# A change to a kernel

A Trainium2 kernel in Tile. Each change is traced through the code before it is run; then its result is given, and at the end why.

## The inputs

From the reference program:

~~~python
D_MODEL = 1024
BATCH = 1
SEQ = 128
DEPTH = 2
DEC_BATCH = 1
DEC_SEQ = 1024
PAST_LEN = 256
GRID_W = 64
N_EVEN = (DEPTH + 1) // 2
N_ODD = DEPTH // 2
DA_HEADS = 4
DA_QK = 64
DA_V = 2 * DA_QK
DA_WIDTH = DA_HEADS * DA_V
S5_WIDTH = D_MODEL - DA_WIDTH
S5_CH = 16
S5_GROUPS = S5_WIDTH // S5_CH
S5_STATE = 64
IN_WIDTH = 3 * DA_WIDTH + S5_WIDTH
POOL_WINDOWS = (2, 4, 8, 16)
POOL_GROUPS = len(POOL_WINDOWS)
POOL_CH = D_MODEL // POOL_GROUPS
FF_HIDDEN = 4 * D_MODEL
N_MOD = 6
ROPE_BASE = 10000.0
Q_BLOCK = 128
EPS = 1e-6
kernel_name = 'hybrid_diffattn_s5_pool_diffusion_step'
~~~

The reference program's inputs, by name, type and shape:

~~~text
x_prompt: float32 [1, 128, 1024]
x_sample: float32 [1, 1024, 1024]
cache_k: float32 [1, 1, 256, 4, 128]
cache_v: float32 [1, 1, 256, 4, 128]
state_s5: float32 [1, 1, 2, 32, 64, 2]
c: float32 [1, 1024]
c_ctx: float32 [1024]
mod_w: float32 [2, 1024, 6144]
mod_b: float32 [2, 6144]
norm_g: float32 [2, 2, 1024]
mix_w_in: float32 [1, 1024, 2048]
mix_w_out: float32 [1, 1024, 1024]
diff_lambda_qk: float32 [1, 4, 64]
diff_subln_g: float32 [1, 128]
s5_lambda_re: float32 [1, 2, 32, 64]
s5_lambda_im: float32 [1, 2, 32, 64]
s5_log_dt: float32 [1, 2, 32]
s5_b_re: float32 [1, 2, 32, 64, 16]
s5_b_im: float32 [1, 2, 32, 64, 16]
s5_c_re: float32 [1, 2, 32, 16, 64]
s5_c_im: float32 [1, 2, 32, 16, 64]
s5_d: float32 [1, 512]
s5_w_glu: float32 [1, 512, 512]
pool_w: float32 [1, 4, 256, 256]
pool_scale: float32 [1, 1024]
ff_w1: float32 [2, 1024, 4096]
ff_w2: float32 [2, 4096, 1024]
final_norm_g: float32 [1024]
~~~

## The kernel

This version passes the check below. Parts that the changes do not touch are left out, as marked.

~~~python
import math
import numpy as np
import concourse.bass as bass
import concourse.tile as tile
from concourse import mybir
from concourse.masks import make_identity
F32 = mybir.dt.float32
F32R = mybir.dt.float32r
I32 = mybir.dt.int32
AF = mybir.ActivationFunctionType
ALU = mybir.AluOpType
AX = mybir.AxisListType
PSUM = bass.MemoryType.PSUM
DRAM = bass.MemoryType.DRAM
D = 1024
KT = 8
TL, TX = 1024, 128
NTOK = TL + TX
NB = 3
BN = 384
BX = BN + 2
HEADS = 4
PAST = 256
KEYS = TL + PAST
G = 32
C8 = 8
NCL, NCX = TL // C8, TX // C8
CX0 = NCL + 2
UC = CX0 + NCX
NPS = 3 * G + 256 + 2 * KT
SLOTS = UC + 1
BBN = 512 + 4 * UC
FF = 4096
NFF = FF // 128
EPS = 1e-6
RB = 3
CV = 5
SC = lambda n: (0, 0) if n < 4 else (2, 2)
PIN = "TPVSA"
PINA = "T"
L0 = (3,)
MI = 4
CMB = "A"
SO = 1
FP = (range(8), range(8), ())
TS = 4
T0 = 1
TABV = (0,)
SH1 = 3
YV = (0,)
GF = (True, True)
SQV = ()
SQP = ()
LS = 4
NS = 22
KH = (0, 3)
KN = {5: 0, 32: 3}
NP = 2
NQ = 0
MODT = (0, 1, 2, 3, 4, 5, 10, 11)
MODV = ((24, 40),)
TB = 3
MB = 2
LAM_INIT = 0.8 - 0.6 * math.exp(-0.3 * 0)
WINDOWS = (2, 4, 8, 16)
MAGIC = 12582912.0
SEGS = [[(0, BN, 0)], [(0, BN, 0)], [(0, 256, 0), (256, BN, 1)]]
def build(nc, tc, a, o, probe=None):
    pinned = set()
    class Engine:
        def __init__(self, name, e):
            self.name, self.e = name, e
        def __getattr__(self, op):
            f = getattr(self.e, op)
            def call(*args, **kw):
                ins = f(*args, **kw)
                if self.name in pinned:
                    tc.keep_in_program_order(ins)
                return ins
            return call
    V, A, T, P, S_ = (Engine(n, e) for n, e in (("V", nc.vector), ("A", nc.scalar), ("T", nc.tensor),
# ... lines 82 to 84 left out
    def pr(name, ap):
        if probe is not None:
            probe(nc, name, ap)
    class Pool:
        def __init__(self, name, side=None, space=None, waits="tile"):
            kw = dict(name=name, bufs=1)
            if waits is not None:
                kw["reuse_waits"] = waits
            if space is not None:
                kw["space"] = space
            if side is not None:
                kw["side"] = side
            self.cm = tc.tile_pool(**kw)
            self.p = self.cm.__enter__()
        def __call__(self, shape, dt, name, bufs=1, tag=None):
            return self.p.tile(shape, dt, name=name, tag=tag or name, bufs=bufs)
        def close(self):
            self.cm.__exit__(None, None, None)
    def tt(e, out, x, y, op):
        return e.tensor_tensor(out, x, y, op=op)
    def stt(e, out, x, s, y, op0, op1):
        e.scalar_tensor_tensor(out, x, s, y, op0=op0, op1=op1)
# ... lines 107 to 115 left out
    K = Pool("consts", side="left")
    ident = K([128, 128], F32, "ident")
    make_identity(nc, ident)
    ones32 = K([128, 32], F32, "ones32")
    V.memset(ones32, 1.0)
    selbc = K([128, 128], F32, "selbc")
# ... lines 122 to 127 left out
    def part(n, pat=None, **kw):
        v = pk_[0][:, off[0]:off[0] + n]
        off[0] += n
        return v.rearrange(pat, **kw) if pat else v
# ... lines 132 to 141 left out
    modc = [K([128, 48, 2], F32, f"modc{l}") for l in range(2)]
    avec = [K([128, KT, 2], F32, f"avec{i}") for i in range(4)]
    gps = K([128, KT, 2], F32, "gps")
    W = Pool("W", side="left")
    turns = [0]
    def raw_tile(shape, dt=F32):
        turns[0] = (turns[0] + 1) % 3
        return W(shape, dt, "raw", bufs=2) if turns[0] else W(shape, dt, "raw1")
    WA = [Pool("WA", side="left")]
    WB = [2]
    GB = [2]
    YB = [3]
    H = Pool("H", side="left")
    UR = Pool("u", side="left")
    ar8, ai8, ar16, ai16 = (UR([128, 2, G], F32, nm) for nm in ("ar8", "ai8", "ar16", "ai16"))
    def u_tile():
        return UR([128, C8, UC], F32, "U", bufs=4)
    pmm = Pool("pmm", side="left", space=PSUM)
    psn = Pool("psn", side="left", space=PSUM)
    def bcast(ap, shape):
        return ap.to_broadcast(shape)
    def table_set(name):
        return nc.scalar.preload_act_table_set(name)
    table_set("silu_and_others")
    IT = Pool("inT", side="right")
    inT = IT([128, G, 2, 128], F32, "inT")
    S = Pool("s5p", side="right")
# ... lines 169 to 177 left out
    V.memset(csil[:, :, 2:32], 0.0)
    ms_tile = lambda: S([128, 512], F32, "ms", bufs=2)
    def mod_steps(layer, n, rawp=None, resp=None):
        gp = lambda shape, nm: psn(shape, F32, nm, bufs=GB[0], tag="g")
        pm = []
        raws = {}
        def load(k2):
            raws[k2] = (rawp or (lambda: raw_tile([128, 2, 512])))()
            dma(raws[k2], a["mod_w"][MODT.index(n), k2])
        def quarter(k2):
            if k2 == 0:
                pm.append(gp([128, 512], "pm"))
            if k2 not in raws:
                load(k2)
            raw = raws[k2]
            for j in range(2):
                k = 2 * k2 + j
                g = k % 4
                T.matmul(pm[0][32 * g:32 * g + 32], csil[:, k], raw[:, j], start=k < 4, stop=k >= 4,
                         tile_position=(0, 32 * g))
            if k2 == 3:
                pm.append(ms_tile())
                last_ms[0] = A.activation(pm[1], pm[0], AF.Copy)
        def result():
            ms = pm[1]
            p2 = resp() if resp else gp([128, 4, 2], "p2")
            for j in range(4):
                last_p2[0] = T.matmul(p2[:, j], ms[:, 128 * j:128 * j + 128], sel2, start=True, stop=True)
            tt(V, modc[layer][:, 4 * n:4 * n + 4], p2,
               modb[:, layer, 4 * n:4 * n + 4, None].to_broadcast([128, 4, 2]), ALU.add)
        return [lambda k2=k2: quarter(k2) for k2 in range(4)] + [result, load]
    def mod_chunk(layer, n, rawp=None):
        for f in mod_steps(layer, n, rawp)[:5]:
            f()
    def scale_vec(i):
        layer, half = divmod(i, 2)
        s = modc[layer][:, (3 * half + 1) * 8:(3 * half + 2) * 8]
        stt(V, avec[i], s, 1.0, ng[:, i, :, None].to_broadcast([128, KT, 2]), ALU.add, ALU.mult)
    last_bc = [None]
    last_p2 = [None]
    last_ms = [None]
    def norm_sums(xb, sq, s4, done=False):
        if not done:
            A.activation(s4, xb[0], AF.Square)
            for k in range(1, KT):
                A.activation(sq(k), xb[k], AF.Square)
                tt(V, s4, s4, sq(k, True), ALU.add)
            pb = psn([128, BN], F32, "npb", bufs=GB[0], tag="g")
            last_bc[0] = T.matmul(pb, selbc, s4, start=True, stop=True)
            return pb
        ps = psn([128, BN], F32, "nps", bufs=GB[0], tag="g")
        for k in range(KT):
            g = k % 4
            T.matmul(ps[32 * g:32 * g + 32], ones32, sq(k, True), start=k < 4, stop=k >= 4, tile_position=(0, 32 * g))
        A.activation(s4, ps, AF.Copy)
        pb = psn([128, BN], F32, "npb", bufs=GB[0], tag="g")
        last_bc[0] = T.matmul(pb, selbc, s4, start=True, stop=True)
        return pb
    def norm_root(pb, y, u):
        A.activation(y, pb, AF.Ln, bias=epsc)
        A.activation(y, y, AF.Exp, scale=-0.5)
        tt(V, u, y, y, ALU.mult)
        stt(V, u, pb, epsc, u, ALU.add, ALU.mult)
        V.tensor_scalar(u, u, -0.5, 1.5, op0=ALU.mult, op1=ALU.add)
        tt(V, y, y, u, ALU.mult)
        return y
    def sq_tile(more=False):
        last = []
        def sq(k, again=False):
            if not again:
                last[:] = [hid([128, BN], F32, ("ph", "pl")[k % 2]) if more else HP([128, BN], F32, "r", bufs=2)]
            return last[0]
        return sq
    def norm_stats(xb, more=False):
        pb = norm_sums(xb, sq_tile(more), HP([128, BN], F32, "s", bufs=2))
        return norm_root(pb, HP([128, BN], F32, "y", bufs=YB[0]), HP([128, BN], F32, "s", bufs=2))
    def gains(i, b, k0, xs, hi, lo):
        for k, (x_, h_, l_) in enumerate(zip(xs, hi, lo), k0):
            for s0, s1, r in SEGS[b]:
                g, xk = avec[i][:, k, r:r + 1], x_[:, s0:s1]
                act = A.activation(h_[:, s0:s1], xk, AF.Copy, scale=g)
                stt(V, l_[:, s0:s1], xk, g, h_[:, s0:s1], ALU.mult, ALU.subtract)
        return act
    def shift_columns(s, hi, lo):
        A.activation(hi[:, :, BN:BX], s, AF.Copy)
        tt(V, lo[:, :, BN:BX], s, hi[:, :, BN:BX], ALU.subtract)
    parts = lambda t: [t[:, k] for k in range(t.shape[1])]
    def weights(src, shape, scale=None, nm="w", nb=None, pool=None):
        return split(load_raw(src, shape), shape, scale, nm, nb, pool)
    def load_raw(src, shape):
        raw = raw_tile(shape)
        dma(raw, src)
        return raw
    def split(raw, shape, scale=None, nm="w", nb=None, pool=None):
        pool, nb = pool or WA[0], nb or WB[0]
        hi = pool(shape, F32R, nm + "h", bufs=nb)
        lo = pool(shape, F32R, nm + "l", bufs=nb)
        if scale is None:
            A.activation(hi, raw, AF.Copy)
            tt(V, lo, raw, hi, ALU.subtract)
        else:
            A.activation(hi, raw, AF.Copy, scale=scale)
            stt(V, lo, raw, scale, hi, ALU.mult, ALU.subtract)
        return hi, lo
    def mm3(p, w, x, nk, order=None):
        n = 0
        for k in order or range(nk):
            for wi, xi in ((0, 0), (0, 1), (1, 0)):
                last = T.matmul(p, w[wi][:, k], x[xi][k], start=n == 0, stop=n == 3 * nk - 1)
                n += 1
        return last
    hb, wu, ys = [], [], []
    xh = [H([128, 2, BX if 6 < i < 11 else BN], F32, f"x{i}") for i in range(12)]
    xs = [[xh[i][:, k, :BN] for i in range(4 * b, 4 * b + 4) for k in range(2)] for b in range(NB)]
    nraw = [0]
    def rawx():
        nraw[0] += 1
        if nraw[0] % (RB + MB) < MB:
            t = S([128, C8, UC], F32, "mraw", tag="usm", bufs=2)
            return t.rearrange("p s c -> p (s c)")[:, :1024].rearrange("p (j n) -> p j n", j=2)
        return raw_tile([128, 2, 512])
    def load_x(b, q):
        for i in range(4 * b, 4 * b + 4):
            q(xh[i][:, :, :BN], a["x"][b][:, 2 * (i % 4):2 * (i % 4) + 2])
    scratch = lambda: u_tile().rearrange("p s c -> p (s c)")[:, :BN]
    sqs = {}
    def squares_x(b, ks):
        if b not in sqs:
            sqs[b] = H([128, KT, BX if b else BN], F32, f"sq{b}", tag=f"hi{min(b + 1, 2)}")[:, :, :BN]
        for k in ks:
            if (b, k) in SQV:
                tt(V, sqs[b][:, k], xs[b][k], xs[b][k], ALU.mult)
            elif (b, k) in SQP:
                tt(P, sqs[b][:, k], xs[b][k], xs[b][k], ALU.mult)
            else:
                A.activation(sqs[b][:, k], xs[b][k], AF.Square)
    def sums(b):
        return norm_sums(xs[b], lambda k, again=False: sqs[b][:, k], scratch(), True)
    def root(b, pb):
        ys.append(norm_root(pb, H([128, BN], F32, f"y{b}"), scratch()))
    def split_x(b):
        hi, lo = H([128, KT, BX if b == 2 else BN], F32R, f"hi{b}"), []
        if b == 0:
            squares_x(b, range(2 * LS))
        for n in range(4 * b, 4 * b + 4):
            k = 2 * (n % 4)
            if b == 0 and k + 2 * LS < KT:
                squares_x(b, (k + 2 * LS, k + 2 * LS + 1))
            l_ = H([128, 2, BX if b == 2 else BN], F32R, f"lo{n}", tag=f"x{n - 1 if n else 12}")
            act = gains(0, b, k, xs[b][k:k + 2], parts(hi[:, k:k + 2]), parts(l_))
            if b == 2:
                shift_columns(modc[0][:, k:k + 2], hi[:, k:k + 2], l_)
            lo.extend(parts(l_))
        hb.append((parts(hi), lo))
        return act
    res = lambda: psA([128, 4, 128], F32, "pt", bufs=2)[:, :, :2]
    m2, m3 = mod_steps(0, 2, rawx, res), mod_steps(0, 3, rawx, res)
    for f in m2[:4]:
# ... lines 336 to 344 left out
    wr.append(load_raw(a["w_in"][1], [128, KT, 128]))
    wu.append(split(wr[0], [128, KT, 128]))
    with tc.issue_after(last_ms[0].ins):
        load_x(1, dma2)
    act = split_x(0)
    wu.append(split(wr[1], [128, KT, 128]))
    def expf(y, x, n):
        t = S([128, 36], F32, "ex_t")[:, :n]
# ... lines 353 to 356 left out
        V.tensor_scalar(k, t, 1.4426950408889634, MAGIC, op0=ALU.mult, op1=ALU.add)
# ... lines 358 to 361 left out
        V.tensor_scalar(p, r, cf[7], None, op0=ALU.mult)
        for i in (6, 5, 4, 3, 2, 1):
            stt(V, p, p, cf[i], r, ALU.add, ALU.mult)
        V.tensor_scalar(p, p, 1.0, None, op0=ALU.add)
        V.tensor_scalar(k, k, 127.0 + 8388608.0, None, op0=ALU.add)
        V.tensor_scalar(k.bitcast(I32), k.bitcast(I32), 23, None, op0=ALU.logical_shift_left)
# ... lines 368 to 390 left out
    V.tensor_scalar(kk, kk, MAGIC, None, op0=ALU.add)
# ... lines 392 to 407 left out
    tt(V, pw[:, :, 1], trig, mag[:, None, :].to_broadcast([128, 2, G]), ALU.mult)
    def cmul(e, ore, oim, xr, xi, yr, yi, tmp, neg_im=False):
        tt(e, ore, xr, yr, ALU.mult)
        tt(e, tmp, xi, yi, ALU.mult)
        tt(e, ore, ore, tmp, ALU.subtract)
        tt(e, oim, xr, yi, ALU.mult)
        tt(e, tmp, xi, yr, ALU.mult)
        tt(e, oim, oim, tmp, ALU.add)
# ... lines 416 to 474 left out
    def table(src, pwr, g0, n, x, tmp):
        sh = [128, n, C8, 16]
        q = lambda j: pwr[:, j, :, g0:g0 + n].rearrange("p s g -> p g s")[:, :, :, None].to_broadcast(sh)
        w = lambda j: src[j][:, g0:g0 + n, None, :].to_broadcast(sh)
        return x[:, 0], x[:, 1], tmp.rearrange("p (g s h) -> p g s h", g=n, s=C8), q, w
    def in_table(oc, after):
        g0 = 4 * oc
        xr, xi, tmp, q, w = table((bb[:, 0], bb[:, 1]), pin, g0, 4, S([128, 2, 4, C8, 16], F32, "in_ri", bufs=TB),
# ... lines 483 to 492 left out
    def project(w, b):
        p = pmm([128, BX], F32, "pmm", bufs=4)
        last = mm3(p[:, :BX if b == 2 else BN], w, hb[b], KT)
        if b == 2:
            cf = K([128, 2], F32, "pcf", bufs=2)
            A.activation(cf, p[:, BN:BX], AF.Copy)
            return p[:, :BN], last, cf
        return p[:, :BN], last
    U = [u_tile() for i in range(4)]
# ... lines 502 to 530 left out
    R = Pool("mix", side="left")
    ST = R([128, G, 2, SLOTS], F32, "ST").rearrange("p g r s -> p r g s")
    def carry(e, g0, n, m, t1, t2):
        k = UC // 2
        cur, nxt = ST[:, :, g0:g0 + n, 2 - m:2 - m + 2 * k - 1:2], ST[:, :, g0:g0 + n, 3 - m:3 - m + 2 * k - 1:2]
        sh = [128, 2, n, k]
        tt(e, t1, cur, ar8[:, :, g0:g0 + n, None].to_broadcast(sh), ALU.mult)
        tt(e, t2, cur[:, ::-1], ai8[:, :, g0:g0 + n, None].to_broadcast(sh), ALU.mult)
        tt(e, t1, t1, t2, ALU.add)
        tt(e, nxt, nxt, t1, ALU.add)
    wq = {}
    def proj_load(i):
        if i < 12:
            wq[i] = W([128, KT, 128], F32, "raw1")
            dma(wq[i], a["w_in"][4 + i])
    def proj_split(i):
        if i < 12:
            wq[i] = split(wq[i], [128, KT, 128], scale=0.125 if i % 3 == 0 else None)
# ... lines 549 to 574 left out
    RP = Pool("rope", side="right")
# ... lines 576 to 579 left out
    A.activation(ncim, ncim, AF.Copy, scale=-1.0)
# ... lines 581 to 584 left out
        def products():
            e = V if i in TABV else P
            tt(e, xr, q(0), w(0), ALU.mult)
            tt(e, tmp, q(1), w(1), ALU.mult)
            tt(e, xr, xr, tmp, ALU.add)
            tt(e, xi, q(0), w(1), ALU.mult)
            tt(e, tmp, q(1), w(0), ALU.mult)
            tt(e, xi, xi, tmp, ALU.subtract)
# ... lines 593 to 641 left out
    psn = Pool("psn", side="left", space=PSUM)
    GB[0] = 3
    late = [None]
    def finish(f):
        if late[0]:
            late[0]()
        late[0] = f
    def keys_in(h):
        kk_ = H([128, 2, PAST], F32R, "chl", tag="x11") if h in KH else rp([128, 2, PAST], F32R, "chl")
        raw = kk_.bitcast(F32)[:, 1]
        dma(raw, a["cache_k"][h])
        def last():
            A.activation(kk_[:, 0], raw, AF.Copy)
            tt(V, kk_[:, 1], raw, kk_[:, 0], ALU.subtract)
            dma(kS[h].rearrange("i x m r c -> (x m r) i c")[:, :, TL:KEYS], kk_.bitcast(F32))
        finish(last)
    step = [0]
    def scan(n):
        for _ in range(n):
            if step[0] < NCL // 2:
                scan_step(step[0])
                step[0] += 1
    def unscaled(b, p, cf, z):
        tt(V, z, p, ys[b], ALU.mult)
        scan(SC(n)[0])
        for s0, s1, q in SEGS[b]:
            A.activation(z[:, s0:s1], z[:, s0:s1], AF.Identity, bias=cf[:, q:q + 1])
    def qk_block(h, kind, b, p, cf, mid):
# ... lines 670 to 679 left out
        scan(SC(n)[1])
        def last():
            hl = zz
            if kind == 1 and b == 2:
# ... lines 684 to 698 left out
    def v_block(h, b, p, cf, mid):
# ... lines 700 to 703 left out
        scan(SC(n)[1])
        def last():
            if b == 2:
                dma(o["nv"][h], z[:, 256:384])
            pt = pvt([128, 3, 128], F32, "pvt", bufs=1)
            for j in range(3):
                T.transpose(pt[:, j], z[:, 128 * j:128 * j + 128], ident)
            A.activation(vv, pt, AF.Copy)
            if b < 2:
                dma(vS[h][:, 3 * b:3 * b + 3], vv)
            else:
                dma(vS[h][:, 6:8], vv[:, 0:2])
                dma(vS[h][:, 10:11], vv[:, 2:3])
        finish(last)
    def out_tiles(oc):
        if oc % 2 == 0:
            m = UR([128, BBN], F32, "mE", tag="bb")
            ori = S3([128, 2, 4, 128], F32, "ori", tag="craw")
            return (ori[:, 0], ori[:, 1]), m[:, :512].rearrange("p (g x) -> p g x", g=4), (
                UR([128, 2, 2, UC], F32, "E", tag="pout"), m[:, 512:].rearrange("p (r g c) -> p r g c", r=2, g=2))
        ori = [S3([128, 4, 128], F32, nm, tag="in_ri", bufs=2) for nm in ("orr", "oii")]
        return ori, S3([128, 4, 128], F32, "mt"), [W([128, 2, 2, UC], F32, "E", tag="raw", bufs=2) for _ in range(2)]
    def out_load(oc, ori, mt):
        g0 = 4 * oc
        for r, x in enumerate(ori):
            dma(x, oS[r, g0:g0 + 4].rearrange("g p m -> p g m"))
        dma(mt, mS[g0:g0 + 4].rearrange("g s h x -> (s h) g x"))
    def out_states(oc, g2, E):
        gg = 4 * oc + 2 * g2
        A.activation(E[0:64], ST[0:64, :, gg:gg + 2, 0:UC], AF.Copy)
        A.activation(E[64:128, :, :, 0:NCL], ST[64:128, :, gg:gg + 2, 0:NCL][:, :, :, ::-1], AF.Copy)
        A.activation(E[64:128, :, :, CX0:UC], ST[64:128, :, gg:gg + 2, CX0:UC][:, :, :, ::-1], AF.Copy)
        V.memset(E[64:128, :, :, NCL:CX0], 0.0)
# ... lines 737 to 751 left out
    def load_head(h):
        Q = [HB([128, NTOK], F32R, f"Q{m}", bufs=2) for m in range(2)]
# ... lines 754 to 758 left out
        def rows(t, r0, src):
            for x in range(2):
                dma(t[r0 + 32 * x:r0 + 32 * x + 32].bitcast(F32), src[x])
# ... lines 762 to 775 left out
    def mod_load(j):
        i, j = divmod(j, 4)
        if i < 4:
            if j == 0:
                mods[i] = mod_steps(0, MODT[4 + i], mraw)
            mods[i][5](j)
    def before(n):
# ... lines 783 to 793 left out
        if 0 <= oc < 8:
            out_products(oc, *outs.pop(oc))
    def after(n):
        i, k = divmod(n, 3)
        for m in range(G // 2):
            if tab_at(m) == n:
                tabs[m] = s5_table(m)
                tabs[m][0]()
        oc = n - NS
        if 0 <= oc < 8:
            assert step[0] >= NCL // 2
            ori, mt, E = outs[oc] = out_tiles(oc)
            out_load(oc, ori, mt)
    def post(n):
        oc = n + 1 - NS
        if 0 <= oc < 8:
            assert step[0] >= NCL // 2
            for g2 in range(2):
                carry(V, 4 * oc + 2 * g2, 2, 2, *(RP([128, 2, 2, UC // 2], F32, nm) for nm in ("sc1", "sc2")))
        oc = n - NS
        if 0 <= oc < 8:
            for g2 in range(2):
                out_states(oc, g2, outs[oc][2][g2])
# ... lines 817 to 819 left out
    for i in range(12):
# ... lines 821 to 825 left out
        for b in (2, 0, 1):
# ... lines 827 to 835 left out
            if n == NS + 9:
# ... lines 837 to 839 left out
                HB = Pool("heads", side="right")
                KL = [[HB([128, KEYS + TX], F32R, f"Kl{j}{m}") for m in range(2)] for j in range(2)]
# ... lines 842 to 856 left out
    for _ in loads:
# ... lines 858 to 865 left out
    BA = Pool("blkA", side="left")
    ga = [BA([128, KT, BX], F32R, "blk", bufs=3) for _ in range(NB)]
    AT = Pool("att", side="right")
# ... lines 869 to 871 left out
    SP = [pS([128, KEYS], F32, f"SP{m}") for m in range(2)]
# ... lines 873 to 890 left out
    def top(i, m):
        n = KEYS if work[i][1] < 8 else TX
        V.tensor_reduce(cur[i][0][:, m:m + 1], SP[m][:, 0:n], AX.X, ALU.max, negate=True)
    def exps(i, m):
        nm, ll, ee = cur[i]
        n = KEYS if work[i][1] < 8 else TX
        e = AT([128, KEYS], F32, f"e{m}", bufs=4 - 2 * m)
        sum_ = ll[:, 0:1] if m else hd[work[i][0]][4][:, work[i][1]:work[i][1] + 1]
        last_set[0] = A.activation(e[:, :n], SP[m][:, 0:n], AF.Exp, bias=nm[:, m:m + 1], accum_out=sum_)
        ee.append(e[:, :n])
    def ratio(i):
        h, qb = work[i]
        ll = cur[i][1]
        cf = AT([128, 1], F32, "cf", bufs=2)
        V.reciprocal(cf, ll)
        V.tensor_scalar(cf, cf, hd[h][4][:, qb:qb + 1], lamn, op0=ALU.mult, op1=ALU.mult)
        cur[i] = (cf, cur[i][2])
    def combine(i):
        cf, ee = cur.pop(i)
        stt(V, ee[0], ee[1], cf, ee[0], ALU.mult, ALU.add)
        st[i] = ee[0]
    wt = {}
    def turn(i, k0):
        if k0 == 0:
            wt[i] = AT([128, 10, 128], F32, "wt", bufs=2)
        n = 4 if work[i][1] < 8 else 1 - k0 // 4
        if n == 0:
            return
        pt = pT([128, 4, 128], F32, "tp", bufs=2)
        for j in range(n):
            T.transpose(pt[:, j], st[i][:, 128 * (k0 + j):128 * (k0 + j + 1)], ident)
        A.activation(wt[i][:, k0:k0 + n], pt[:, :n], AF.Copy)
# ... lines 923 to 934 left out
        def copies():
            if two:
                A.activation(wt[t][:, 8:10], po[:, 0:2], AF.Copy)
            if i >= 0:
                if h not in ofs:
                    ofs[h] = RP([128, 9, 128], F32, "of", tag=("cos", "sin")[h % 2]), AT([128, 4, 9], F32, "vv", bufs=2)
                A.activation(ofs[h][0][:, qb], po[:, 2], AF.Copy)
        def squares():
            if i >= 0:
                of, vv = ofs[h]
                V.scalar_tensor_tensor(RP([128, 128], F32, "sq", tag="sc1"), of[:, qb], 1.0, of[:, qb], op0=ALU.mult,
                                       op1=ALU.mult, accum_out=vv[:, 3, qb:qb + 1])
# ... lines 947 to 953 left out
        V.tensor_scalar(y.bitcast(I32), v.bitcast(I32), 1, None, op0=ALU.logical_shift_right)
# ... lines 955 to 981 left out
        for _ in range(4 if i else 5):
# ... lines 983 to 986 left out
        P.tensor_scalar(uf, uf, 0.044715, 1.0, op0=ALU.mult, op1=ALU.add)
        tt(P, uf, uf, yf, ALU.mult)
        yield
        A.activation(uf, uf, AF.Tanh, scale=math.sqrt(2.0 / math.pi))
# ... lines 991 to 1021 left out
    loads, norms, done = None, [], None
# ... lines 1023 to 1060 left out
        done = values(t, v) if t >= 0 else None
# ... lines 1062 to 1075 left out
        for _ in g:
# ... lines 1077 to 1097 left out
    XP = Pool("xp", side="left")
    BB = Pool("blkB", side="left")
    HP = Pool("hid", side="right")
    V.memset(selbc, 1.0 / D)
    psn = Pool("ps2", side="left", space=PSUM)
    GB[0] = 2
    YB[0] = 3
# ... lines 1105 to 1110 left out
    WB[0] = 3
    p1 = lambda shape: psn(shape, F32, "p1", bufs=2)
    p2 = lambda shape: psn(shape, F32, "p2", bufs=4)
    hid = lambda shape, dt, nm: HP(shape, dt, nm, bufs=4)
    cb = HP([128, 2, D], F32, "cb")
    def kinds():
        for r in range(2):
            for hf in range(2):
                p = p1([128, 512])
                for k in range(4):
                    T.matmul(p[:, 128 * k:128 * k + 128], csil[:, 4 * hf + k, r:r + 1].to_broadcast([128, 128]),
                             ident, start=True, stop=True)
                A.activation(cb[:, r, 512 * hf:512 * hf + 512], p, AF.Copy)
    nv = [0]
    def mod_vec(layer, t):
        raw = raw_tile([128, D])
        dma(raw, a["mod_v"][nv[0]])
        nv[0] += 1
        for r in range(2):
            V.scalar_tensor_tensor(HP([128, D], F32, "mj"), raw, 1.0, cb[:, r], op0=ALU.mult, op1=ALU.mult,
                                   accum_out=modc[layer][:, t, r:r + 1])
    def mod_bias(layer, t0, t1):
        m = modc[layer][:, t0:t1]
        tt(V, m, m, modb[:, layer, t0:t1, None].to_broadcast([128, t1 - t0, 2]), ALU.add)
    x, ah = [], []
    blk2 = lambda: (BA([128, KT, BX], F32R, "blk", bufs=3), BB([128, KT, BX], F32R, "blk", bufs=3))
    for b in range(NB):
        t = BB([128, KT, BX], F32R, "blk", bufs=3)
        for k in range(4):
            src = hid([128, BN], F32, ("ph", "pl")[k % 2])
            dma(src, cS[k][:, b * BN:(b + 1) * BN])
            A.activation(t[:, k, :BN], src, AF.Copy)
# ... lines 1143 to 1146 left out
    def mm_cat(p, w, b):
        n = 0
        for k in (4, 5, 6, 7, 0, 1, 2, 3):
            t, j = (ah[b], k) if k < 4 else (ga[b], k - 4)
            for wi, xi in ((0, 0), (0, 1), (1, 0)):
                T.matmul(p, w[wi][:, k], t[:, 4 * xi + j, :BN], start=n == 0, stop=n == 23)
                n += 1
    def add_to(b, k, p, gate):
        for s0, s1, r in SEGS[b]:
            stt(V, x[b][:, k, s0:s1], p[:, s0:s1], gate[:, k, r:r + 1], x[b][:, k, s0:s1], ALU.mult, ALU.add)
    rr = [None] * NB
    def norm_block(i, b):
        hi, lo = blk2()
        gains(i, b, 0, parts(x[b]), parts(hi), parts(lo))
        if b == 0:
            shift_columns(modc[i // 2][:, 24 * (i % 2):24 * (i % 2) + 8], hi, lo)
        rr[b] = norm_stats(parts(x[b]))
        return hi, lo
    def norm_pieces(i, b, out, first):
        hi, lo = blk2()
        out.append((hi, lo))
        y = rr[b] = HP([128, BN], F32, "y", bufs=YB[0])
        def split_(k):
            gains(i, b, k, *(parts(t[:, k:k + 2]) for t in (x[b], hi, lo)))
            if b == 0 and k == KT - 2:
                shift_columns(modc[i // 2][:, 24 * (i % 2):24 * (i % 2) + 8], hi, lo)
        if first:
            for k in range(0, KT, 2):
                split_(k)
            yield
        pb = norm_sums(parts(x[b]), sq_tile(), HP([128, BN], F32, "s", bufs=2))
        yield
        norm_root(pb, y, HP([128, BN], F32, "s", bufs=2))
        if not first:
            for k in range(0, KT, 2):
                yield
                split_(k)
    h1, nps = [], []
    wo = {}
    order = [(d, b) for d in range(6) for b in range(NB)] + [(d, b) for b in range(NB) for d in range(6, KT)]
    t0, t1 = MODV[0]
    for n, (d, b) in enumerate(order):
        if n == 3:
            kinds()
# ... lines 1191 to 1195 left out
        for dd in range(d, min(d + 2, KT)):
            if dd not in wo:
                wo[dd] = weights(a["w_out"][dd], [128, KT, 128], nm="w2", nb=3, pool=W2)
        p = p2([128, BN])
        mm_cat(p, wo[d], b)
        add_to(b, d, p, modc[0][:, 16:24])
        if d == KT - 1 and b < NB - 1:
            nps.append(norm_pieces(1, b, h1, GF[b]))
        elif d == KT - 1:
            h1.append(norm_block(1, b))
        if nps and next(nps[0], 0) == 0:
            nps.pop(0)
    def mlp(layer, h, after, extra=None):
        gate = modc[layer][:, 40:48]
        prev = None
        y = list(rr)
        def second(w2, b, hd_):
            for d in range(KT):
                p = p2([128, BN])
                n = 0
                for j in range(2):
                    for wi, hi_ in ((0, 0), (0, 1), (1, 0)):
                        T.matmul(p, w2[j][wi][:, d], hd_[j][hi_], start=n == 0, stop=n == 5)
                        n += 1
                add_to(b, d, p, gate)
        for c in range(NFF // 2):
            w1 = [weights(a["w1"][layer, 2 * c + j], [128, KT, 128]) for j in range(2)]
            w2 = []
            for j in range(2):
                raw = raw_tile([128, KT, 128])
                dma(raw, a["w2"][layer, 2 * c + j].rearrange("p (k m) -> p k m", k=KT))
                hi = W2([128, KT, 128], F32R, "w2h", bufs=3)
                lo = W2([128, KT, 128], F32R, "w2l", bufs=3)
                A.activation(hi, raw, AF.Copy)
                tt(V, lo, raw, hi, ALU.subtract)
                w2.append((hi, lo))
            cf = []
            for b in range(NB):
                hh = []
                for j in range(2):
                    n = BX if b == 0 else BN
                    p = p1([128, BX])
                    mm3(p[:, :n], w1[j], [parts(t[:, :, :n]) for t in h[b]], KT)
                    if b == 0:
                        cf.append(HP([128, 2], F32, "cf", bufs=6))
                        V.tensor_copy(cf[j], p[:, BN:BX])
                    r = HP([128, BN], F32, "r", bufs=2)
                    tt(V, r, p[:, :BN], y[b], ALU.mult)
                    for s0, s1, q in SEGS[b]:
                        A.activation(r[:, s0:s1], r[:, s0:s1], AF.Relu, bias=cf[j][:, q:q + 1])
                    ph = hid([128, BN], F32R, "ph")
                    A.activation(ph, r, AF.Square)
                    s = HP([128, BN], F32, "s", bufs=2)
                    tt(V, s, r, r, ALU.mult)
                    pl = hid([128, BN], F32R, "pl")
                    tt(V, pl, s, ph, ALU.subtract)
                    hh.append((ph, pl))
                if extra is not None:
                    extra(c, b)
                if prev is not None:
                    second(*prev)
                    if c == NFF // 2 - 1 and b > 0:
                        after(b - 1)
                prev = (w2, b, hh)
        second(*prev)
        after(NB - 1)
    hs = []
    def after_mlp0(b):
        if b == 0:
            scale_vec(2)
            scale_vec(3)
            tt(V, gps, modc[1][:, 16:24], pscale[:, :, None].to_broadcast([128, KT, 2]), ALU.mult)
        if b < 2:
            hs.append(norm_block(2, b))
        else:
            nps.append(norm_pieces(2, 2, hs, True))
            next(nps[0])
    def mods_1(c, b):
        if c < 12:
            for t in ((0, 1), (2,), (3,))[b]:
                mod_vec(1, 4 * c + t)
            if c == 11 and b == 2:
                mod_bias(1, 0, 48)
    for g in nps:
        for _ in g:
            pass
    nps.clear()
    mlp(0, h1, after_mlp0, mods_1)
    mx = HP([128, 2 * D], F32, "mx", tag="cb")
    band = mx[:, 0:512].rearrange("p (g t) -> p g t", g=4)
    dma(band, a["band"])
    pws = [weights(a["pool_w"][i], [128, 4, 256], nm="w2", nb=3, pool=W2) for i in range(2)]
    yn = list(rr)
    def shift_products(r):
        c = (HP([128, D], F32, "mj") if r else mx[:, 1024:]).rearrange("p (g t) -> p g t", g=4)
        for gp in range(2):
            p = p1([128, 2, 256])
            for gi in range(2):
                n = 0
                for kk in range(2):
                    for hi_, wi in ((0, 0), (0, 1), (1, 0)):
                        T.matmul(p[:, gi], hs[0][hi_][:, 4 * gp + 2 * gi + kk, BN + r:BN + r + 1].to_broadcast([128, 128]),
                                 pws[gp][wi][:, 2 * gi + kk], start=n == 0, stop=n == 5)
                        n += 1
            A.activation(c[:, 2 * gp:2 * gp + 2], p, AF.Copy)
        return c
    csh = [None, None]
    def window_products(i):
        s0 = 112 * i if i < 9 else TL
        b, e = divmod(s0, BN)
        if i in (0, SH1):
            csh[i > 0] = shift_products(int(i > 0))
        if e + 128 <= BN:
            yr = yn[b][0:1, e:e + 128]
        else:
            yr = HP([1, 128], F32, "yr")
            V.tensor_copy(yr[:, 0:BN - e], yn[b][0:1, e:BN])
            V.tensor_copy(yr[:, BN - e:128], yn[b + 1][0:1, 0:128 - BN + e])
        py = psn([128, 1], F32, "py", bufs=GB[0], tag="g")
        T.matmul(py, yr, ones32[0:1, 0:1], start=True, stop=True)
        yc = HP([128, 1], F32, "yc", bufs=3)
        A.activation(yc, py, AF.Copy)
        if e + 128 <= BN:
            ht = [t[:, :, e:e + 128] for t in hs[b]]
        else:
            ht = [raw_tile([128, KT, 128], F32R) for _ in range(2)]
            n = BN - e
            for j in range(2):
                V.tensor_copy(ht[j][:, :, 0:n], hs[b][j][:, :, e:BN])
                V.tensor_copy(ht[j][:, :, n:128], hs[b + 1][j][:, :, 0:128 - n])
        ys = []
        for gp in range(2):
            p = p1([128, 2, 256])
            for gi in range(2):
                g = 2 * gp + gi
                n = 0
                for kk in range(2):
                    for hi_, wi in ((0, 0), (0, 1), (1, 0)):
                        T.matmul(p[:, gi], ht[hi_][:, 2 * g + kk], pws[gp][wi][:, 2 * gi + kk], start=n == 0, stop=n == 5)
                        n += 1
            for gi in range(2):
                yt = hid([128, 256], F32, ("ph", "pl")[gi])
                cs_ = csh[i == 9][:, 2 * gp + gi]
                if (gi + 2 * gp) in YV:
                    stt(V, yt, p[:, gi], yc, cs_, ALU.mult, ALU.add)
                else:
                    A.activation(yt, p[:, gi], AF.Copy, scale=yc)
                    tt(P, yt, yt, cs_, ALU.add)
                ys.append(yt)
        return ys
    def window_means(i, ys):
        s0 = 112 * i if i < 9 else TL
        c0, c1 = (8 if 0 < i < 9 else 0), (120 if i < 8 else 128)
        for hf in range(2):
            p = p2([128, 4, 128])
            for d in range(4):
                g = 2 * hf + d // 2
                T.matmul(p[:, d, c0:c1], ys[g][:, 128 * (d % 2):128 * (d % 2) + 128], band[:, g, c0:c1],
                         start=True, stop=True)
            for d in range(4):
                dd = 4 * hf + d
                t0 = s0 + c0
                while t0 < s0 + c1:
                    b_ = t0 // BN
                    t1 = min(s0 + c1, (b_ + 1) * BN)
                    xs = x[b_][:, dd, t0 - b_ * BN:t1 - b_ * BN]
                    r = int(i == 9)
                    stt(V, xs, p[:, d, t0 - s0:t1 - s0], gps[:, dd, r:r + 1], xs, ALU.mult, ALU.add)
                    t0 = t1
    h2 = []
    ws = [window_products(0)]
    for i in range(10):
        if i < 9:
            ws.append(window_products(i + 1))
        window_means(i, ws[i])
        if i in (3, 6, 9):
            nps.append(norm_pieces(3, i // 3 - 1, h2, i == 9))
        for _ in range(NP if 0 < i < 9 else 20 if i else NQ):
            if nps and next(nps[0], 0) == 0:
                nps.pop(0)
    def final(b):
        y = norm_stats(parts(x[b]), b > 0)
        for k in range(KT):
            xk = x[b][:, k]
            if k not in FP[b]:
                stt(V, xk, xk, ng[:, 4, k:k + 1], y, ALU.mult, ALU.mult)
            else:
                A.activation(xk, xk, AF.Copy, scale=ng[:, 4, k:k + 1])
                tt(P, xk, xk, y, ALU.mult)
            dma(o["y"][b][:, k], xk)
    mlp(1, h2, final)
    tc_ln.__exit__(None, None, None)
    W2.close()
    WA[0].close()
    HP.close()
    psn.close()
    BB.close()
    XP.close()
# ... lines 1394 to 1397 left out
def rope_perm():
    p = np.zeros(128, np.int64)
    for m in range(2):
        for half in range(2):
            for r in range(16):
                i = m * 32 + half * 16 + r
                p[i] = m * 64 + half * 32 + r
                p[i + 64] = m * 64 + half * 32 + r + 16
    return p
# ... lines 1407 to 1423 left out
def band_table():
    e = np.zeros((128, 4, 128), np.float32)
    for g, w in enumerate(WINDOWS):
        for t in range(128):
            lo, hi = max(t - w // 2, 0), min(t + w // 2, 128)
            e[lo:hi, g, t] = np.float32(1.0) / np.float32(hi - lo)
            e[t, g, t] -= np.float32(1.0)
    return e
def layouts(inp):
    c = lambda x: np.ascontiguousarray(x)
    a = {}
    tok = np.concatenate([inp["x_sample"][0], inp["x_prompt"][0]], 0)
    a["x"] = c(tok.reshape(NB, BN, KT, 128).transpose(0, 3, 2, 1))
    sel2 = np.zeros((128, 2), np.float32)
    for j in range(4):
        sel2[32 * j, 0] = sel2[32 * j + 1, 1] = 1.0
    dp = lambda x: x[0].transpose(0, 2, 1).reshape(128, G)
    ldt = np.broadcast_to(inp["s5_log_dt"][0][:, None, :], (2, 64, G)).reshape(128, G)
    a["pack"] = c(np.concatenate([
# ... lines 1443 to 1482 left out
OUTS = {"y": (NB, 128, KT, BN), "nk": (HEADS, 128, TX), "nv": (HEADS, 128, TX), "ns": (128, 2, G)}
def results(r):
    c = np.ascontiguousarray
    tok = r["y"].transpose(0, 3, 2, 1).reshape(NTOK, D)
    perm = rope_perm()
    nk = np.empty_like(r["nk"])
    nk[:, perm] = r["nk"]
    return (c(tok[TL:][None]), c(tok[:TL][None]), c(nk.transpose(2, 0, 1)[None, None]),
            c(r["nv"].transpose(2, 0, 1)[None, None]),
            c(r["ns"].reshape(2, 64, 2, G).transpose(0, 3, 1, 2)[None, None]))
def kernel(**inputs):
# ... lines 1494 to 1498 left out
    a = {n: nc.dram_tensor(f"in_{n}_dram", v.shape, mybir.dt.from_np(v.dtype), kind="ExternalInput").ap()
         for n, v in arrays.items()}
    o = {n: nc.dram_tensor(f"out_{n}_dram", s, F32, kind="ExternalOutput").ap() for n, s in OUTS.items()}
# ... lines 1502 to 1506 left out
~~~

## The check

Each version is built for the chip and then run in the instruction-level simulator with its race detector on. The run must end, and the outputs must be finite and agree with the reference within bounds. A version can fail by a data race, a semaphore race, a deadlock, NaN or inf, wrong values, a read of memory that it has not written, or a refusal by the build. The simulator fills memory that was never written with NaN and refuses most reads of bytes that still belong to an earlier tile. Tile gives a tile its slot at its first write; tiles of one tag take their slots in the order in which the code first writes them, while other ready work may be reordered; a deadlock over slots is found when the kernel is built. The race detector takes semaphore waits and drains, with what follows from them, as order. Queue order serves between TensorE's matmuls and transposes, except in the row-tile case below; on another engine it does not order a compute instruction's write after an earlier compute instruction's read, whatever the distance. It also counts as data races, when nothing orders them, two engines on one PSUM bank and 32-partition quadrant, reads included; two matmuls from different row tiles of one tiling mode into one bank and quadrant; and two Pool instructions in which different Q7 cores both read or both write the same 16 partitions, the cores being counted from each operand's start partition. A wait on an engine's compute instruction covers its earlier compute instructions. Most reads of SBUF or PSUM bytes last written under another tensor's name are refused, padding included.

## Change 1, to the kernel above

~~~diff
--- before.py
+++ after.py
@@ -213,25 +213,17 @@
         layer, half = divmod(i, 2)
         s = modc[layer][:, (3 * half + 1) * 8:(3 * half + 2) * 8]
         stt(V, avec[i], s, 1.0, ng[:, i, :, None].to_broadcast([128, KT, 2]), ALU.add, ALU.mult)
-    last_bc = [None]
     last_p2 = [None]
     last_ms = [None]
-    def norm_sums(xb, sq, s4, done=False):
-        if not done:
-            A.activation(s4, xb[0], AF.Square)
-            for k in range(1, KT):
-                A.activation(sq(k), xb[k], AF.Square)
-                tt(V, s4, s4, sq(k, True), ALU.add)
-            pb = psn([128, BN], F32, "npb", bufs=GB[0], tag="g")
-            last_bc[0] = T.matmul(pb, selbc, s4, start=True, stop=True)
-            return pb
+    def norm_sums(sq):
         ps = psn([128, BN], F32, "nps", bufs=GB[0], tag="g")
         for k in range(KT):
             g = k % 4
-            T.matmul(ps[32 * g:32 * g + 32], ones32, sq(k, True), start=k < 4, stop=k >= 4, tile_position=(0, 32 * g))
+            T.matmul(ps[32 * g:32 * g + 32], ones32, sq[:, k], start=k < 4, stop=k >= 4, tile_position=(0, 32 * g))
+        s4 = scratch()
         A.activation(s4, ps, AF.Copy)
         pb = psn([128, BN], F32, "npb", bufs=GB[0], tag="g")
-        last_bc[0] = T.matmul(pb, selbc, s4, start=True, stop=True)
+        T.matmul(pb, selbc, s4, start=True, stop=True)
         return pb
     def norm_root(pb, y, u):
         A.activation(y, pb, AF.Ln, bias=epsc)
@@ -241,16 +233,6 @@
         V.tensor_scalar(u, u, -0.5, 1.5, op0=ALU.mult, op1=ALU.add)
         tt(V, y, y, u, ALU.mult)
         return y
-    def sq_tile(more=False):
-        last = []
-        def sq(k, again=False):
-            if not again:
-                last[:] = [hid([128, BN], F32, ("ph", "pl")[k % 2]) if more else HP([128, BN], F32, "r", bufs=2)]
-            return last[0]
-        return sq
-    def norm_stats(xb, more=False):
-        pb = norm_sums(xb, sq_tile(more), HP([128, BN], F32, "s", bufs=2))
-        return norm_root(pb, HP([128, BN], F32, "y", bufs=YB[0]), HP([128, BN], F32, "s", bufs=2))
     def gains(i, b, k0, xs, hi, lo):
         for k, (x_, h_, l_) in enumerate(zip(xs, hi, lo), k0):
             for s0, s1, r in SEGS[b]:
@@ -312,7 +294,7 @@
             else:
                 A.activation(sqs[b][:, k], xs[b][k], AF.Square)
     def sums(b):
-        return norm_sums(xs[b], lambda k, again=False: sqs[b][:, k], scratch(), True)
+        return norm_sums(sqs[b])
     def root(b, pb):
         ys.append(norm_root(pb, H([128, BN], F32, f"y{b}"), scratch()))
     def split_x(b):
@@ -1155,33 +1137,62 @@
         for s0, s1, r in SEGS[b]:
             stt(V, x[b][:, k, s0:s1], p[:, s0:s1], gate[:, k, r:r + 1], x[b][:, k, s0:s1], ALU.mult, ALU.add)
     rr = [None] * NB
-    def norm_block(i, b):
-        hi, lo = blk2()
-        gains(i, b, 0, parts(x[b]), parts(hi), parts(lo))
-        if b == 0:
-            shift_columns(modc[i // 2][:, 24 * (i % 2):24 * (i % 2) + 8], hi, lo)
-        rr[b] = norm_stats(parts(x[b]))
-        return hi, lo
-    def norm_pieces(i, b, out, first):
+    h1, nps, rooted = [], [], set()
+    def pull():
+        if nps and next(nps[0], 0) == 0:
+            nps.pop(0)
+    def until_rooted(i, b):
+        while (i, b) not in rooted:
+            pull()
+    def begin(g):
+        next(g)
+        nps.append(g)
+    def summer(b, acc, e):
+        def square(k):
+            if k == 0:
+                A.activation(acc, x[b][:, k], AF.Square)
+            else:
+                sq = HP([128, BN], F32, "r", bufs=2)
+                A.activation(sq, x[b][:, k], AF.Square)
+                tt(e, acc, acc, sq, ALU.add)
+        def means():
+            pb = psn([128, BN], F32, "npb", bufs=GB[0], tag="g")
+            T.matmul(pb, selbc, acc, start=True, stop=True)
+            return pb
+        return square, means
+    def norm_gen(i, b, out, order, e):
         hi, lo = blk2()
         out.append((hi, lo))
         y = rr[b] = HP([128, BN], F32, "y", bufs=YB[0])
+        square, means = summer(b, y, e)
         def split_(k):
             gains(i, b, k, *(parts(t[:, k:k + 2]) for t in (x[b], hi, lo)))
             if b == 0 and k == KT - 2:
                 shift_columns(modc[i // 2][:, 24 * (i % 2):24 * (i % 2) + 8], hi, lo)
-        if first:
+        if order == "both":
+            for k in range(KT):
+                square(k)
+                if k % 2:
+                    split_(k - 1)
+                yield
+        if order == "split":
             for k in range(0, KT, 2):
                 split_(k)
-            yield
-        pb = norm_sums(parts(x[b]), sq_tile(), HP([128, BN], F32, "s", bufs=2))
+                yield
+        if order != "both":
+            for k in range(0, KT, 2):
+                square(k)
+                square(k + 1)
+                yield
+        yield
+        pb = means()
         yield
         norm_root(pb, y, HP([128, BN], F32, "s", bufs=2))
-        if not first:
+        rooted.add((i, b))
+        if order == "sums":
             for k in range(0, KT, 2):
                 yield
                 split_(k)
-    h1, nps = [], []
     wo = {}
     order = [(d, b) for d in range(6) for b in range(NB)] + [(d, b) for b in range(NB) for d in range(6, KT)]
     t0, t1 = MODV[0]
@@ -1199,17 +1210,15 @@
         p = p2([128, BN])
         mm_cat(p, wo[d], b)
         add_to(b, d, p, modc[0][:, 16:24])
-        if d == KT - 1 and b < NB - 1:
-            nps.append(norm_pieces(1, b, h1, GF[b]))
-        elif d == KT - 1:
-            h1.append(norm_block(1, b))
-        if nps and next(nps[0], 0) == 0:
-            nps.pop(0)
+        if d == KT - 1:
+            begin(norm_gen(1, b, h1, "split", P))
+        else:
+            pull()
     def mlp(layer, h, after, extra=None):
         gate = modc[layer][:, 40:48]
         prev = None
         y = list(rr)
-        def second(w2, b, hd_):
+        def second(w2, b, hd_, post=None):
             for d in range(KT):
                 p = p2([128, BN])
                 n = 0
@@ -1218,6 +1227,9 @@
                         T.matmul(p, w2[j][wi][:, d], hd_[j][hi_], start=n == 0, stop=n == 5)
                         n += 1
                 add_to(b, d, p, gate)
+                if post:
+                    next(post)
+                pull()
         for c in range(NFF // 2):
             w1 = [weights(a["w1"][layer, 2 * c + j], [128, KT, 128]) for j in range(2)]
             w2 = []
@@ -1239,6 +1251,8 @@
                     if b == 0:
                         cf.append(HP([128, 2], F32, "cf", bufs=6))
                         V.tensor_copy(cf[j], p[:, BN:BX])
+                    if c == 0:
+                        until_rooted(2 * layer + 1, b)
                     r = HP([128, BN], F32, "r", bufs=2)
                     tt(V, r, p[:, :BN], y[b], ALU.mult)
                     for s0, s1, q in SEGS[b]:
@@ -1250,6 +1264,7 @@
                     pl = hid([128, BN], F32R, "pl")
                     tt(V, pl, s, ph, ALU.subtract)
                     hh.append((ph, pl))
+                    pull()
                 if extra is not None:
                     extra(c, b)
                 if prev is not None:
@@ -1257,8 +1272,9 @@
                     if c == NFF // 2 - 1 and b > 0:
                         after(b - 1)
                 prev = (w2, b, hh)
-        second(*prev)
-        after(NB - 1)
+        last = after(NB - 1)
+        second(*prev, last)
+        nps.append(last)
     hs = []
     def after_mlp0(b):
         if b == 0:
@@ -1266,20 +1282,15 @@
             scale_vec(3)
             tt(V, gps, modc[1][:, 16:24], pscale[:, :, None].to_broadcast([128, KT, 2]), ALU.mult)
         if b < 2:
-            hs.append(norm_block(2, b))
+            begin(norm_gen(2, b, hs, "split", P))
         else:
-            nps.append(norm_pieces(2, 2, hs, True))
-            next(nps[0])
+            return norm_gen(2, b, hs, "both", P)
     def mods_1(c, b):
         if c < 12:
             for t in ((0, 1), (2,), (3,))[b]:
                 mod_vec(1, 4 * c + t)
             if c == 11 and b == 2:
                 mod_bias(1, 0, 48)
-    for g in nps:
-        for _ in g:
-            pass
-    nps.clear()
     mlp(0, h1, after_mlp0, mods_1)
     mx = HP([128, 2 * D], F32, "mx", tag="cb")
     band = mx[:, 0:512].rearrange("p (g t) -> p g t", g=4)
@@ -1303,6 +1314,9 @@
     def window_products(i):
         s0 = 112 * i if i < 9 else TL
         b, e = divmod(s0, BN)
+        until_rooted(2, b)
+        if e + 128 > BN:
+            until_rooted(2, b + 1)
         if i in (0, SH1):
             csh[i > 0] = shift_products(int(i > 0))
         if e + 128 <= BN:
@@ -1369,12 +1383,19 @@
             ws.append(window_products(i + 1))
         window_means(i, ws[i])
         if i in (3, 6, 9):
-            nps.append(norm_pieces(3, i // 3 - 1, h2, i == 9))
-        for _ in range(NP if 0 < i < 9 else 20 if i else NQ):
-            if nps and next(nps[0], 0) == 0:
-                nps.pop(0)
-    def final(b):
-        y = norm_stats(parts(x[b]), b > 0)
+            begin(norm_gen(3, i // 3 - 1, h2, "split" if i == 9 else "sums", V if i == 9 else P))
+        for _ in range(4 if i else 0):
+            pull()
+    def final_gen(b):
+        y = HP([128, BN], F32, "y", bufs=YB[0])
+        square, means = summer(b, y, V)
+        for k in range(KT):
+            square(k)
+            yield
+        yield
+        pb = means()
+        yield
+        norm_root(pb, y, HP([128, BN], F32, "s", bufs=2))
         for k in range(KT):
             xk = x[b][:, k]
             if k not in FP[b]:
@@ -1383,7 +1404,15 @@
                 A.activation(xk, xk, AF.Copy, scale=ng[:, 4, k:k + 1])
                 tt(P, xk, xk, y, ALU.mult)
             dma(o["y"][b][:, k], xk)
+            yield
+    def final(b):
+        if b < 2:
+            begin(final_gen(b))
+        else:
+            return final_gen(b)
     mlp(1, h2, final)
+    while nps:
+        pull()
     tc_ln.__exit__(None, None, None)
     W2.close()
     WA[0].close()
~~~

### Trace

1. The diff, hunk by hunk.
 - Hunk 1: `last_bc` goes. `norm_sums(sq)` keeps only the squares-in-PSUM form, PSUM tag "g", with `s4 = scratch()` in pool `UR`.
 - Hunk 2: `sq_tile` and `norm_stats` go.
 - Hunk 3: `sums(b)` calls `norm_sums(sqs[b])`.
 - Hunk 4: `norm_block` and `norm_pieces` go. `pull`, `until_rooted`, `begin`, `summer` and `norm_gen` arrive, using tags "y" (3 slots), "r" (2), "s" (2), "blk" (3 in `BA`, 3 in `BB`) and PSUM "g" (2).
 - Hunk 5: the output-projection loop calls `begin` at d == 7, else `pull`.
 - Hunk 6: `second` takes a `post` generator and pulls once per d.
 - Hunks 7 and 8: `until_rooted(2 * layer + 1, b)` when c == 0, after the first matmuls; a pull per j.
 - Hunk 9: the last `second` is interleaved with the last generator.
 - Hunk 10: `after_mlp0` begins or returns generators; the drain of `nps` before `mlp(0, ...)` goes.
 - Hunk 11: `window_products` calls `until_rooted`.
 - Hunk 12: the window loop begins norm 3; `final` becomes a generator.
 - Hunk 13: `while nps: pull()` at the end.

2. Does `norm_sums` still write before it reads? `ps` gets four matmuls with `start=k < 4`, one per 32-partition group, then four accumulating ones. `A.activation(s4, ps, AF.Copy)` then fills `s4`, and `selbc` multiplies it. `scratch` is defined later in `build`, but the name is looked up at the call, after its definition. Same data as before, so this closes. Whether an unprinted line names `last_bc` cannot be seen.

3. Are the operands of `summer` legal? `acc` is the SBUF tile `y`; `sq` is SBUF tag "r". ScalarE writes both. `tt(e, acc, acc, sq, ALU.add)` on P touches SBUF only, as GpSimd must. `means` multiplies `selbc`, set to 1/1024, by `acc`, giving the mean on all partitions. The first write of `y` is `square(0)`, and `norm_root` later overwrites `y` from `pb`. Nothing reads `y` early. Legal.

4. Do the "y" slots come free in order? y(2,0) is first written in `after(0)` at c = 15, b = 1, after the code's last `y[0]` read at c = 15, b = 0. y(3,0) starts at i = 3, when `window_products(4)` has been written; window 3 (s0 = 336, e = 336) was the last to read `yn[0]`. y(3,1) starts at i = 6, after window 6 (s0 = 672, e = 288, spanning into block 2). No slot cycle here.

5. Do the "blk" slots come free? hi(1,0) takes a `BA` slot that `ga[0]` leaves after `mm_cat` at (7,0), and lo takes one from `ah[0]`. hs[0] follows h1[0] after c = 15, b = 0. h2[0] follows hs[0], last read by `window_products(3)` and `shift_products(1)`, both written before i = 3 begins norm 3. Free in time.

6. Are all eight columns of `h1[b]` written before `mm3` reads them? The removed lines were
 `for g in nps:` / `for _ in g:` / `pass`, which ran every remaining piece before `mlp(0, ...)`. They go, so what has been issued must be counted.
 The tail of `order` is (6,0),(7,0),(6,1),(7,1),(6,2),(7,2).
 - (6,0): `nps` is empty, so `pull` does nothing.
 - (7,0): `begin(norm_gen(1, 0, h1, "split", P))`. `next(g)` allocates hi and lo, runs `split_(0)` (columns 0, 1) and yields.
 - (6,1): `pull` runs `split_(2)` of generator (1,0).
 - (7,1): `begin` for block 1, only its `split_(0)`; no pull, because the pull is in the `else`.
 - (6,2): `pull` resumes `nps[0]`, still (1,0): `split_(4)`.
 - (7,2): `begin` for block 2, its `split_(0)`.
 So h1[0] has columns 0 to 5; h1[1] and h1[2] have 0 and 1. `split_(6)` of block 0, together with its `shift_columns` for rows 6 and 7, is not issued.

7. Does anything pull between that loop and the read? The unprinted lines in the loop are unchanged and precede the definition of nothing named `pull`; an effect on `nps` there is not visible. After the loop come only definitions, then `mlp(0, h1, after_mlp0, mods_1)`. In `mlp` at c = 0, the w1 and w2 loads contain no pull. Then b = 0, j = 0 runs
 `mm3(p[:, :n], w1[j], [parts(t[:, :, :n]) for t in h[b]], KT)`
 with n = BX = 386. `mm3` loops k over 0..7 and reads `x[xi][k]` for hi and lo, so k = 6 and 7 of both are read, the shift columns at 384 and 385 included.

8. Does `until_rooted(1, 0)` close this? It stands after `mm3` and after `V.tensor_copy(cf[j], p[:, BN:BX])`. Only there do the pulls run `split_(6)`, the squares, `means` and `norm_root`. The guard protects the read of `y[b]` in `tt(V, r, p[:, :BN], y[b], ALU.mult)`, not the read of `h[b]`. Tile takes dependences from the order in which the code makes accesses, so the later `split_(6)` is a write after a read of that matmul, not a write it waits for. The question stays open against the kernel.

9. What bytes does that read meet? hi of (1,0) has its slot since `split_(0)`; columns 6 and 7 of that slot were last written as a `ga` tile, and those of lo as an `ah` tile, both under other names. No write under the new name has reached them. The simulator refuses this matmul's read of bytes last written under another tensor's name.

10. Block 1, for completeness. After `until_rooted(1, 0)` in j = 0, the generator stands finished but not popped. The pull at the end of j = 0 pops it, and the one at the end of j = 1 runs `split_(2)` of block 1. With `prev` None no `second` pulls. Then b = 1 reads all eight columns with only 0 to 3 written. The same fault recurs, so one miscounted trip does not decide the verdict.

11. The later readers. `window_products` calls `until_rooted(2, b)` before it reads `hs`, and in both "split" and "both" orders the splits precede the root, so those reads are covered. In the last `second(*prev, last)`, `next(post)` runs eight times; `add_to(b, d, ...)` precedes `square(d)`, and `split_(k - 1)` follows both of its columns. Sound.

12. Could another failure come earlier? The PSUM "g" tag holds one `npb` over one yield beside one `py`, and 2 slots suffice. No build-time slot cycle was found, since the late split only waits on an earlier matmul. SBUF growth is nil: tags and counts are reused.

13. Weighing: the fault in steps 6 to 9 lies in program order, so every schedule has it, and it is met at the first `mm3` of the first MLP. The forecast is a refused read of bytes that still hold another tile's data; wrong values would follow only if that read were allowed.

Verdict before the run: it reads memory that it has not written, or goes out of bounds (chance of passing: 4 in 100).

### Result

The version read memory that it had not written, or went out of bounds.

~~~text
RuntimeError: Attempt to read data for sbuf tensor blk_7426 (id: 953) accessed memory that's potentially conflicting with
  - wh_3692 (line 100, 
~~~

## Trying a fix

Steps 6 to 9 found this fault. The refused tensor `blk_7426` fits an `h1` tile, and `wh_3692` names the other bytes' tensor, likely an earlier weight tile, not `ga`; the message is cut there. Every split must precede `mm3`, also in the "sums" order, where `rooted` comes first.

~~~diff
--- before.py
+++ after.py
@@ -1138,5 +1138,5 @@
             stt(V, x[b][:, k, s0:s1], p[:, s0:s1], gate[:, k, r:r + 1], x[b][:, k, s0:s1], ALU.mult, ALU.add)
     rr = [None] * NB
-    h1, nps, rooted = [], [], set()
+    h1, nps, rooted, splitted = [], [], set(), set()
     def pull():
         if nps and next(nps[0], 0) == 0:
@@ -1144,4 +1144,7 @@
     def until_rooted(i, b):
         while (i, b) not in rooted:
+            pull()
+    def until_split(i, b):
+        while (i, b) not in splitted:
             pull()
     def begin(g):
@@ -1168,4 +1171,6 @@
         def split_(k):
             gains(i, b, k, *(parts(t[:, k:k + 2]) for t in (x[b], hi, lo)))
+            if k == KT - 2:
+                splitted.add((i, b))
             if b == 0 and k == KT - 2:
                 shift_columns(modc[i // 2][:, 24 * (i % 2):24 * (i % 2) + 8], hi, lo)
@@ -1246,4 +1251,6 @@
                 hh = []
                 for j in range(2):
+                    if c == 0:
+                        until_split(2 * layer + 1, b)
                     n = BX if b == 0 else BN
                     p = p1([128, BX])
~~~

Before its first `mm3`, each block now has all eight columns of hi and lo issued, and block 0 its shift columns too. The root stays behind the matmuls. The generators are already in `nps`, so the new loop ends, and no tile is added. The "y", "blk" and "g" slots still free in order. What remains is a later fault that this early stop hid, in the windows, the final generators or an unprinted line. Chance of passing: 84 in 100.

The patched version passed the check.

The pass confirms that issuing the last splits before `mm3` cures the fault (not run on a chip). "The root stays behind the matmuls" is false in general: it holds for blocks 0 and 1 of norm 1, while block 2's root falls in the pulls of `second`, and norm 3's "sums" blocks are rooted before the window loop ends. The printed `split` names its hi tile `nm + "h"`, which is `wh` by default, so `wh_3692` fits a weight tile. Which weight tile it was, and how its bytes came to lie under the `blk` slot, rests on left-out lines.

## Why change 1 failed

The rule, from the check: most reads of SBUF or PSUM bytes last written under another tensor's name are refused. Before the change, `GF = (True, True)` made `norm_pieces` issue all splits of a block in its first piece, at (7,0) for block 0 and at (6,2) for block 1, and `norm_block(1, b)` issued those of block 2 at (7,2). So every operand was written ahead of `mlp(0, ...)`; the drain `for g in nps:` had only block 1's root left to run. The fault came with cutting the splits into four pieces without enough pulls or a guard before `mm3`. A chip would be harmed: in the code's own order the matmul precedes the missing writes, so it would multiply stale data (not run).

The trace in hindsight. The forecast before the run was right. Steps 6 to 8 decided it, by counting the splits issued before `mm3`.

Step 6 is false at "`shift_columns` for rows 6 and 7": the call writes columns 384 and 385 of all eight rows, so the read is short already at row 0. The printed `mm_cat` reads, and the printed fill of `ah` writes, only to `:BN`, so those two columns may hold a tile older than `ga` and `ah`. Step 9 looked only at rows 6 and 7. Which read was refused is not named.

Step 10 is false at "finished but not popped": after `rooted.add` a "split" generator ends, `next` gives 0, and that same pull pops it. The two later pulls run `split_(2)` and `split_(4)`, so "only 0 to 3 written" should be 0 to 5; rows 6 and 7 are still missing, and the patched version guards block 1 too.

Step 4 is false at "y(2,0) is first written in `after(0)`": `begin` runs only `split_(0)` there, and the first write of that `y`, `square(0)`, comes four pulls later, in `second` at c = 15, b = 2. It is still after the last read of `y[0]`, so the step's conclusion about the slot stands.

Steps 7 and 9 leaned partly on left-out lines.

To carry over. When a change turns a finished preparation into a generator pulled in pieces, count the pieces issued before each reader, and check that the guard stands before the first read of every output, the operand tiles as well as the statistic.
